# A change to a kernel

A Trainium2 kernel in raw Bass. Each change is traced through the code before it is run; then its result is given, and at the end why.

## The inputs

From the reference program:

~~~python
D_MODEL = 1024
BATCH = 1
SEQ = 256
DEPTH = 2
CHUNK = 64
N_BRANCH = 4
W_BRANCH = 512
LRU_HEADS = 8
LRU_BLOCK = W_BRANCH // LRU_HEADS
LRU_CONV = 4
LRU_C = 8.0
SWA_HEADS = 8
SWA_KV_HEADS = 2
SWA_HEAD_DIM = W_BRANCH // SWA_HEADS
SWA_WINDOW = 128
SWA_PREV_CHUNKS = SWA_WINDOW // CHUNK - 1
ROPE_THETA = 10000.0
MLSTM_HEADS = 4
MLSTM_HEAD_DIM = W_BRANCH // MLSTM_HEADS
CONV_WIDTH = 31
D_FF = 2816
FFN_RESIDUAL = 0.5
PLE_DIM = 256
N_NORMS = 4
LN_EPS = 1e-5
DEEPNORM_ALPHA = (2 * DEPTH) ** 0.25
DEEPNORM_BETA = (8 * DEPTH) ** -0.25
MASK_VALUE = -1e30
_COLS = (W_BRANCH, W_BRANCH,
         SWA_HEADS * SWA_HEAD_DIM, SWA_KV_HEADS * SWA_HEAD_DIM, SWA_KV_HEADS * SWA_HEAD_DIM,
         W_BRANCH, W_BRANCH, W_BRANCH, W_BRANCH, MLSTM_HEADS, MLSTM_HEADS,
         W_BRANCH, W_BRANCH,
         N_BRANCH * D_MODEL)
SPLIT_POINTS = tuple(int(c) for c in np.cumsum(_COLS)[:-1])
N_IN = int(sum(_COLS))
MLSTM_F_COL = SPLIT_POINTS[9]
~~~

The reference program's inputs, by name, type and shape:

~~~text
x: float32 [1, 256, 1024]
p: float32 [2, 1, 256, 256]
ln_g: float32 [2, 4, 1024]
ln_b: float32 [2, 4, 1024]
ffn_w_in: float32 [2, 2, 1024, 5632]
ffn_w_out: float32 [2, 2, 2816, 1024]
w_in: float32 [2, 1024, 8968]
b_in: float32 [2, 8968]
conv_w: float32 [2, 4, 512]
conv_b: float32 [2, 512]
w_rg: float32 [2, 2, 8, 64, 64]
b_rg: float32 [2, 2, 512]
lru_lambda: float32 [2, 512]
sinks: float32 [2, 8]
dw_w: float32 [2, 31, 512]
dw_b: float32 [2, 512]
cln_g: float32 [2, 512]
cln_b: float32 [2, 512]
w_br: float32 [2, 4, 512, 1024]
w_out: float32 [2, 1024, 1024]
ple_w: float32 [2, 256, 1024]
ple_gate_w: float32 [2, 1024, 1024]
ple_gate_b: float32 [2, 1024]
~~~

## The kernel

This version passes the check below. Parts that the changes do not touch are left out, as marked.

~~~python
from contextlib import ExitStack
import numpy as np
import concourse.bass as bass
from concourse import mybir
F32 = mybir.dt.float32
F32R = mybir.dt.float32r
ALU = mybir.AluOpType
ACT = mybir.ActivationFunctionType
AX_X = mybir.AxisListType.X
P = 128
DEPTH = 2
T = 256
TT = T // P
D = 1024
KD = D // P
DFF = 2816
NFF = DFF // 256
W = 512
KW = W // P
NB = 4
L = 64
NCH = T // L
PAD = L
TAPS = 31
LTAPS = 4
HEADS_C = 4
ALPHA = float((2 * DEPTH) ** 0.25)
EPS = 1e-5
MASKED = -1e30
RING = 3
SLOT = 2048
A_X, A_Y, B_Q, B_K, B_V = 0, 512, 1024, 1536, 1664
C_Q, C_K, C_V, C_O, C_I, C_F = 1792, 2304, 2816, 3328, 3840, 3844
D_A, D_G, GATES = 3848, 4360, 4872
N_IN = 8968
GROUPS = [D_G, D_A, A_X, A_Y, C_Q, C_K, C_V, C_O, B_Q, "kv"]
ORDER = [0, 2, 1, 3]
STEP_SLOT = (0, 1, 0, 1)
CONV_OPS = TAPS * KW
BY_TOKENS = [(0, 0), (0, 1), (1, 0), (1, 1)]
BY_COLUMNS = [(0, 0), (1, 0), (0, 1), (1, 1)]
FFN_CHUNKS = 3 * NFF
AT_FFN1 = 0
AT_IN = AT_FFN1 + FFN_CHUNKS
AT_STEP = AT_IN + 2 * len(GROUPS)
AT_OUT = AT_STEP + 3 * 2 * NB
AT_FFN2 = AT_OUT + 4
AT_PW = AT_FFN2 + FFN_CHUNKS
AT_PG = AT_PW + 1
CHUNKS = AT_PG + 4
PC_IN = 0
PC_K2 = 70
PC_CW, PC_CB, PC_RG, PC_LAM = 72, 88, 92, 100
PC_DB, PC_CG, PC_CLB = 104, 108, 112
ROWS0 = 116
PC_DW = 116
PC_G = PC_DW + TAPS * KW
PC_B = PC_G + 32
PCN = PC_B + 32
K_ID, K_TRI, K_ROT, K_COS, K_SIN, K_SEL, K_ONE = 0, 128, 256, 384, 640, 896, 1408
K_N = K_ONE + 256
def bias_col(off):
    return PC_IN + (off // P if off < C_I else 30 + (off - D_A) // P)
# ... lines 64 to 81 left out
def build(nc, x, p, ln_g, ln_b, ffn_w_in, ffn_w_out, w_in, b_in, conv_w, conv_b, w_rg, b_rg,
# ... lines 83 to 85 left out
    with ctx:
        def sb(name, shape, dt=F32):
            return ctx.enter_context(nc.sbuf_tensor(name, shape, dt))
        def sem(name):
            return ctx.enter_context(nc.semaphore(name))
        raw = sb("raw", [P, RING, SLOT])
        whi = sb("whi", [P, RING, SLOT], F32R)
        wlo = sb("wlo", [P, RING, SLOT], F32R)
        xtok = sb("xtok", [P, TT, D])
# ... lines 95 to 100 left out
        xhi = sb("xhi", [P, KD, PAD + T], F32R)
# ... lines 102 to 106 left out
        S = sb("S", [P, 8, 1024])
        kc = sb("kc", [P, K_N])
# ... lines 109 to 128 left out
        ones_d = sb("ones_d", [P, P])
# ... lines 130 to 134 left out
        def s4(i):
            return S[:, i, :].rearrange("p (m t) -> p m t", m=KW)
# ... lines 137 to 144 left out
        PT = S[:, 4:6, :].rearrange("p a (h j) -> p a h j", h=8)
# ... lines 146 to 149 left out
        ps = ctx.enter_context(nc.psum_tensor("ps", [P, 8, 512], F32))
        ident = kc[:, K_ID:K_ID + P]
        raw_full = [sem(f"raw_full{i}") for i in range(RING)]
# ... lines 153 to 167 left out
        chunk_used = sem("chunk_used")
# ... lines 169 to 171 left out
        ident_in = sem("ident_in")
# ... lines 173 to 220 left out
        pg_done = sem("pg_done")
# ... lines 222 to 242 left out
        var_made = sem("var_made")
        vec_step = sem("vec_step")
        vw_made = sem("vw_made")
        whi_made = sem("whi_made")
        wlo_made = sem("wlo_made")
        xT_made = sem("xT_made")
        x_in = sem("x_in")
        xhat_T = sem("xhat_T")
        xhat_made = sem("xhat_made")
        xhi_made = sem("xhi_made")
        xlo_made = sem("xlo_made")
        xtok_made = sem("xtok_made")
        z_made = sem("z_made")
        zs_made = sem("zs_made")
        phi = bhi[:, 0, 0:2, :]
        plo = blo[:, 0, 0:2, :]
        block = ctx.enter_context(nc.Block())
        @block.sync
        def _(sp):
            def chunk(c, src, shape, j=0):
                slot = c % RING
                if not (isinstance(j, int) and c < RING):
                    sp.wait_ge(wlo_made, RING * j + (c - RING + 1))
                n = int(np.prod(shape))
                dst = raw[:, slot, 0:n]
                if len(shape) == 2:
                    dst = dst.rearrange("p (k n) -> p k n", k=shape[0])
                elif len(shape) == 3:
                    dst = dst.rearrange("p (k u n) -> p k u n", k=shape[0], u=shape[1])
                for u in range(2):
                    a = (slice(None), slice(None), u) if len(shape) == 3 else \
                        (slice(None), slice(u * shape[0] // 2, (u + 1) * shape[0] // 2))
                    sp.dma_start(dst[a], src[a]).then_inc(raw_full[slot], 16)
            def tiles(w, k0, kn, c0, cn):
                return w.rearrange("(k p) n -> p k n", p=P)[:, k0:k0 + kn, c0:c0 + cn]
            def ffn(c0, l, f):
                win = ffn_w_in[l, f].rearrange("(k p) (u n) -> p k u n", p=P, u=2)
                wout = ffn_w_out[l, f].rearrange("(k p) n -> p k n", p=P)
                def gate_up(c, j, kk, jj=0):
                    chunk(c, win[:, 4 * kk:4 * kk + 4, :, bass.ts(j, 256)], (4, 2, 256), jj)
                gate_up(c0, 0, 0)
                gate_up(c0 + 1, 0, 1)
                gate_up(c0 + 2, 1, 0)
                gate_up(c0 + 3, 1, 1)
                chunk(c0 + 4, wout[:, 0:2, :], (2, 1024))
                with sp.Fori(1, NFF - 1) as j:
                    gate_up(c0 + 2, j + 1, 0, j)
                    gate_up(c0 + 3, j + 1, 1, j)
                    chunk(c0 + 4, wout[:, bass.ts(j, 2), :], (2, 1024), j)
                chunk(c0 + 32, wout[:, 2 * (NFF - 1):2 * NFF, :], (2, 1024))
            for t in range(TT):
                sp.dma_start(xtok[:, t, :], x[0, P * t:P * t + P, :]).then_inc(x_in, 16)
            sp.dma_start(kc[:, K_ID:K_ID + P], consts[:, K_ID:K_ID + P]).then_inc(ident_in, 16)
            for l in range(DEPTH):
                base = l * CHUNKS
                ffn(base + AT_FFN1, l, 0)
                for g, off in enumerate(GROUPS):
                    for kk in range(2):
                        c = base + AT_IN + 2 * g + kk
# ... lines 302 to 314 left out
                    for cg in range(2):
                        chunk(c, tiles(w_out[l], 4 * kk, 4, cg * W, W), (4, W))
                        c += 1
                ffn(base + AT_FFN2, l, 1)
                chunk(base + AT_PW, tiles(ple_w[l], 0, 2, 0, D), (2, D))
                c = base + AT_PG
                for kk in range(2):
                    for cg in range(2):
                        chunk(c, tiles(ple_gate_w[l], 4 * kk, 4, cg * W, W), (4, W))
                        c += 1
            sp.wait_ge(xtok_made, 8 * DEPTH - 1)
            sp.dma_start(out[0, 0:P, :], xtok[:, 0, :]).then_inc(out_done, 16)
            for h in range(2):
                sp.wait_ge(last_made, h + 1)
                sp.dma_start(out[0, P:T, W * h:W * h + W], xtok[:, 1, W * h:W * h + W]).then_inc(out_done, 16)
            sp.wait_ge(out_done, 48)
        @block.gpsimd
        def _(pool):
            step = [0]
            def link(ins):
                step[0] += 1
                ins.then_inc(pool_step, 1)
                pool.wait_ge(pool_step, step[0])
            def load_gb(l, i):
                for dst, src in ((g_bc, ln_g), (b_bc, ln_b)):
                    pool.dma_start(dst[:, :], src[l, i:i + 1, :].to_broadcast([P, D])).then_inc(gb_in, 16)
            def load_layer(l):
                for par in range(2):
                    a = 64 * par
                    pool.dma_start(
                        wbd[a:a + 64, :, a:a + 64],
                        w_rg[l].rearrange("g (m q) i j -> q i (g m) j", q=2)[par]).then_inc(lay_in, 16)
                pool.dma_start(wif[:, :, :], w_in[l].rearrange("(k p) n -> p k n", p=P)[:, :, C_I:C_I + 8]).then_inc(lay_in, 16)
                pool.dma_start(bif[:, :], b_in[l:l + 1, C_I:C_I + 8].rearrange("o (g h) -> (o h) g", g=2),
                               allow_slow_non_contiguous=True).then_inc(lay_in, 16)
                pool.dma_start(cvb[:, :], b_in[l:l + 1, C_V:C_V + W].to_broadcast([P, W])).then_inc(lay_in, 16)
                pool.dma_start(bvb[:, :], b_in[l:l + 1, B_V:B_V + P].to_broadcast([P, P])).then_inc(lay_in, 16)
                pool.dma_start(snk[:, :], sinks[l:l + 1, :].to_broadcast([P, 8])).then_inc(lay_in, 16)
            nc.gpsimd.memset(xhi[:, :, 0:PAD].bitcast(F32), 0.0)
            nc.gpsimd.memset(xlo[:, :, 0:PAD].bitcast(F32), 0.0)
            nc.gpsimd.memset(half[:, :], -0.5)
            nc.gpsimd.memset(ones_d[:, :], 1.0 / W)
            link(nc.gpsimd.memset(wbd[:, :, :], 0.0))
            for l in range(DEPTH):
                prow = S[:, 2 + 3 * l:5 + 3 * l, 0:P]
                def row(tile, a, n, src):
                    pool.dma_start(prow[a:a + n, tile, :], src.rearrange("(r c) -> r c", c=P)).then_inc(rows_in[l], 16)
                row(0, PC_IN, 30, b_in[l, 0:C_I])
                row(0, PC_IN + 30, 40, b_in[l, D_A:N_IN])
# ... lines 364 to 376 left out
                row(2, 32, 32, ln_b[l].rearrange("n c -> (n c)"))
            pool.dma_start(kc[:, K_ID + P:], consts[:, K_ID + P:]).then_inc(consts_in, 16)
            load_gb(0, 0)
            load_layer(0)
            for l in range(DEPTH):
                for i in range(4):
# ... lines 383 to 395 left out
                    for t in range(TT if nn < 4 * DEPTH - 1 else 1):
                        pool.wait_ge(xhat_made, 3 * nn + 2 * t + 1)
                        link(nc.gpsimd.tensor_tensor(xtok[:, t, :], r[:, t, :], g_bc[:, :], ALU.mult))
                        ins = nc.gpsimd.tensor_tensor(xtok[:, t, :], xtok[:, t, :], b_bc[:, :], ALU.add)
                        ins.then_inc(xtok_made, 1)
                    if nn < 4 * DEPTH - 1:
                        pool.wait_ge(xtok_made, 2 * (nn + 1))
                        if i == 0:
                            pool.wait_ge(sc_made, l + 1)
# ... lines 405 to 409 left out
        def _(act):
            made = [0]
            step = [0]
            def link(ins):
                step[0] += 1
                ins.then_inc(act_step, 1)
                act.wait_ge(act_step, step[0])
            def hi(c, j=0, kv=False):
                slot = c % RING
                act.wait_ge(raw_full[slot], 32 * (c // RING + 1) + 32 * j)
                if c >= RING:
                    act.wait_ge(chunk_used, c - RING + 1 + RING * j)
                if kv:
                    src = raw[:, slot, 0:1024].rearrange("p (k n) -> p k n", k=4)
                    dst = whi[:, slot, 0:1536].rearrange("p (k n) -> p k n", k=4)
                    for h in range(2):
                        for u in range(2):
                            nc.scalar.copy(dst[:, :, 128 * h + 64 * u:128 * h + 64 * u + 64],
                                           src[:, :, 64 * h:64 * h + 64])
                    nc.scalar.copy(dst[:, :, 256:384], src[:, :, 128:256]).then_inc(whi_made, 1)
                else:
                    nc.scalar.copy(whi[:, slot, :], raw[:, slot, :]).then_inc(whi_made, 1)
            def his(upto, kv=()):
                while made[0] < min(upto, DEPTH * CHUNKS):
                    hi(made[0], kv=made[0] in kv)
                    made[0] += 1
            def ffn(c0, n0, middle=None):
                def group(n, c, par, j=0):
                    act.wait_ge(gate0_done, n + 1)
                    nc.scalar.activation(sil[:, 0, :], ps[:, 0, 0:256], ACT.Silu).then_inc(silu_made, 1)
                    act.wait_ge(chunk_used, c + 1 + RING * j)
                    nc.scalar.activation(sil[:, 1, :], ps[:, 1, 0:256], ACT.Silu).then_inc(silu_made, 1)
                    act.wait_ge(h_made, 2 * n + 2)
                    nc.scalar.copy(hhi[:, par, :, :], hf[:, :, :]).then_inc(hhi_made, 1)
                his(c0 + 4)
                c = made[0]
                group(n0, c0 + 1, 0)
                if middle is not None:
                    middle()
                with act.Fori(0, (NFF - 1) // 2) as j:
                    for u in range(2):
                        hi(c + 3 * u, 2 * j)
                        hi(c + 3 * u + 1, 2 * j)
                        group(2 * j + (n0 + 1 + u), c0 + 3 + 3 * u, (1 + u) % 2, 2 * j)
                        hi(c + 3 * u + 2, 2 * j)
                made[0] += FFN_CHUNKS - 3
            def split_x(n, l=None, i=None):
                for b in range(4):
                    act.wait_ge(xhat_T, 4 * n + b + 1)
                    if l is None:
                        ins = nc.scalar.copy(xhi[:, 2 * b:2 * b + 2, PAD:PAD + T],
                                             ps[:, 2 + b, :].rearrange("p (k t) -> p k t", k=2))
                    else:
                        for k in (2 * b, 2 * b + 1):
                            g = PC_G + 8 * i + k
                            ins = nc.scalar.activation(xhi[:, k, PAD:PAD + T],
                                                       ps[:, 2 + b, 256 * (k % 2):256 * (k % 2) + 256], ACT.Identity,
                                                       scale=pc[:, l, g:g + 1], bias=pc[:, l, g + 32:g + 33])
                    ins.then_inc(xhi_made, 1)
            def evac(l, dst, func, col, bank, signal, tiles=KW):
                for m in range(tiles):
                    ins = nc.scalar.activation(dst[:, m, :], ps[:, bank + m // 2, 256 * (m % 2):256 * (m % 2) + 256],
                                               func, bias=pc[:, l, col + m:col + m + 1])
                ins.then_inc(signal, 1)
            def flat(bank, n):
                return ps[:, bank:bank + n, :].rearrange("p a b -> p (a b)")
            his(1)
            split_x(0)
            for l in range(DEPTH):
                base = l * CHUNKS
                kv = (base + AT_STEP - 2, base + AT_STEP - 1)
                ffn(base + AT_FFN1, 2 * l * NFF)
                his(base + AT_IN + 3)
                if l == 0:
# ... lines 484 to 488 left out
                def group(g):
                    his(base + AT_IN + 2 * g + 4, kv)
                    act.wait_ge(chunk_used, base + AT_IN + 2 * g + 2)
                    his(base + AT_IN + 2 * g + 5, kv)
                group(0)
# ... lines 494 to 533 left out
                for s in range(8):
# ... lines 535 to 564 left out
                    if s == 5:
# ... lines 566 to 572 left out
                        ins.then_inc(bD_made, 1)
                        act.wait_ge(chunk_used, base + AT_STEP + 12)
                        act.wait_ge(bD_made, l + 1)
                        nc.scalar.copy(bhi[:, 1, :, :], s4(1)).then_inc(bhi_made, 1)
                for h in range(2):
                    act.wait_ge(prod_made, 8 * l + 7 + h)
                    nc.scalar.copy(xhi[:, 4 * h:4 * h + 4, PAD:PAD + T], merged[:, 4 * h:4 * h + 4, :]).then_inc(mhi_made, 1)
                    his(base + AT_OUT + 2 + h)
                his(base + AT_FFN2 + 3)
                split_x(4 * l + 2, l, 1)
                def embed():
                    act.wait_ge(pT_made, l + 1)
                    nc.scalar.copy(phi, S[:, 3, 512:1024].rearrange("p (k t) -> p k t", k=2)).then_inc(phi_made, 1)
                ffn(base + AT_FFN2, (2 * l + 1) * NFF, embed)
                his(base + AT_PW + 3)
                split_x(4 * l + 3, l, 2)
                his(base + CHUNKS)
                for a, (t, c) in enumerate(BY_COLUMNS):
                    act.wait_ge(z_made, 4 * l + a + 1)
                    z = S[:, 5 + t, W * c:W * c + W]
                    nc.scalar.activation(z, z, ACT.Sigmoid).then_inc(zs_made, 1)
                    if a == 0:
                        his(base + CHUNKS + 1)
                    if a == 2:
                        his(base + CHUNKS + 2)
                if l + 1 < DEPTH:
                    his(base + CHUNKS + 3)
                    split_x(4 * l + 4, l, 3)
        @block.vector
        def _(dve):
            made = [0]
            step = [0]
            def link(ins):
                step[0] += 1
                ins.then_inc(vec_step, 1)
                dve.wait_ge(vec_step, step[0])
            def lo(c, j=0, kv=False):
                slot = c % RING
                dve.wait_ge(whi_made, c + 1 + RING * j)
                if kv:
                    src = raw[:, slot, 0:1024].rearrange("p (k n) -> p k n", k=4)
                    high = whi[:, slot, 0:1536].rearrange("p (k n) -> p k n", k=4)
                    dst = wlo[:, slot, 0:1536].rearrange("p (k n) -> p k n", k=4)
                    for a, b, w in [(0, 0, 64), (64, 0, 64), (128, 64, 64), (192, 64, 64), (256, 128, 128)]:
                        ins = nc.vector.tensor_tensor(dst[:, :, a:a + w], src[:, :, b:b + w],
                                                      high[:, :, a:a + w].bitcast(F32), ALU.subtract)
                    ins.then_inc(wlo_made, 1)
                else:
                    nc.vector.tensor_tensor(wlo[:, slot, :], raw[:, slot, :], whi[:, slot, :].bitcast(F32),
                                            ALU.subtract).then_inc(wlo_made, 1)
            def los(upto, kv=()):
                while made[0] < min(upto, DEPTH * CHUNKS):
                    lo(made[0], kv=made[0] in kv)
                    made[0] += 1
            def ffn(c0, n0, middle=None):
                def group(n, par):
                    if not (isinstance(n, int) and n == 0):
                        dve.wait_ge(hlo_made, n)
                    for q in range(2):
                        dve.wait_ge(silu_made, 2 * n + q + 1)
                        nc.vector.scalar_tensor_tensor(hf[:, q, :], sil[:, q, :], 0.5, ps[:, q, 256:512],
                                                       ALU.mult, ALU.mult).then_inc(h_made, 1)
                    dve.wait_ge(hhi_made, n + 1)
                    nc.vector.tensor_tensor(hlo[:, par, :, :], hf[:, :, :], hhi[:, par, :, :].bitcast(F32),
                                            ALU.subtract).then_inc(hlo_made, 1)
                los(c0 + 4)
                c = made[0]
                group(n0, 0)
                if middle is not None:
                    middle()
                with dve.Fori(0, (NFF - 1) // 2) as j:
                    for u in range(2):
                        lo(c + 3 * u, 2 * j)
                        lo(c + 3 * u + 1, 2 * j)
                        group(2 * j + (n0 + 1 + u), (1 + u) % 2)
                        lo(c + 3 * u + 2, 2 * j)
                made[0] += FFN_CHUNKS - 3
            def make_xT(n, l=None, i=None):
                def low(b):
                    nc.vector.tensor_tensor(xlo[:, 2 * b:2 * b + 2, PAD:PAD + T], xT[:, 2 * b:2 * b + 2, :],
                                            xhi[:, 2 * b:2 * b + 2, PAD:PAD + T].bitcast(F32),
                                            ALU.subtract).then_inc(xlo_made, 1)
                for b in range(4):
                    dve.wait_ge(xhi_made, 4 * n + b + 1)
                    if l is None:
                        ins = nc.vector.tensor_copy(wide[:, W * b:W * b + W], ps[:, 2 + b, :])
                    else:
                        for k in (2 * b, 2 * b + 1):
                            g = PC_G + 8 * i + k
                            ins = nc.vector.tensor_scalar(xT[:, k, :], ps[:, 2 + b, 256 * (k % 2):256 * (k % 2) + 256],
                                                          pc[:, l, g:g + 1], pc[:, l, g + 32:g + 33], ALU.mult, ALU.add)
                    ins.then_inc(xT_made, 1)
                    dve.wait_ge(xT_made, 4 * n + b + 1)
                    low(b)
            def half_of(a, t, c):
                return a[:, t, W * c:W * c + W]
            def norm(l, i, quarters, upto):
                nn = 4 * l + i
                if nn == 0:
                    dve.wait_ge(x_in, 32)
                else:
                    dve.wait_ge(xtok_made, 2 * nn)
                def normalise(t):
                    dve.wait_ge(rstd_made, 2 * nn + t + 1)
                    for c in range(1 + t):
                        part = r[:, t, :] if t == 0 else half_of(r, t, c)
                        nc.vector.tensor_scalar(part, part, mv[:, t, 0:1], rstd[:, t:t + 1],
                                                ALU.subtract, ALU.mult).then_inc(xhat_made, 1)
                for a, (t, c, make) in enumerate(quarters):
                    make()
                    ins = nc.vector.bn_stats(stats[:, t, c, :], half_of(r, t, c))
                    if c == 1:
                        link(ins)
                        nc.vector.bn_aggr(mv[:, t, :], stats[:, t, :, :].rearrange("p a b -> p (a b)")).then_inc(var_made, 1)
                    if a == 2:
                        normalise(0)
                normalise(1)
                los(upto)
                if nn < 4 * DEPTH - 1:
                    make_xT(nn + 1, l, i)
            def residual(t, c, acc):
                link(nc.vector.scalar_tensor_tensor(half_of(r, t, c), half_of(xtok, t, c), ALPHA, acc,
                                                    ALU.mult, ALU.add))
            def ffn_quarters(n, last_chunk):
                def make(a, t, c):
                    if a < 3:
                        dve.wait_ge(down_done, 3 * n + a + 1)
                    else:
                        dve.wait_ge(chunk_used, last_chunk + 1)
                    residual(t, c, ps[:, 4 + 2 * t + c, :])
                return [(t, c, lambda a=a, t=t, c=c: make(a, t, c)) for a, (t, c) in enumerate(BY_TOKENS)]
            def log1p(t, s, e, q, pl, between=None):
                link(nc.vector.tensor_scalar(s, e, 2.0, None, ALU.add))
                link(nc.vector.reciprocal(q, s))
                link(nc.vector.tensor_tensor(s, e, q, ALU.mult))
                link(nc.vector.tensor_tensor(q, s, s, ALU.mult))
                link(nc.vector.tensor_scalar(pl, q, 1.0 / 15, None, ALU.mult))
                if between is not None:
                    between()
                for k in (13, 11, 9, 7, 5, 3):
                    link(nc.vector.scalar_tensor_tensor(pl, pl, 1.0 / k, q, ALU.add, ALU.mult))
                link(nc.vector.scalar_tensor_tensor(t, pl, 1.0, s, ALU.add, ALU.mult))
# ... lines 715 to 728 left out
            def branch_low(slot, src, count):
                dve.wait_ge(bhi_made, count)
                nc.vector.tensor_tensor(blo[:, slot, :, :], src, bhi[:, slot, :, :].bitcast(F32),
                                        ALU.subtract).then_inc(blo_made, 1)
            def merged_low(l, h):
                dve.wait_ge(mhi_made, 2 * l + h + 1)
                nc.vector.tensor_tensor(xlo[:, 4 * h:4 * h + 4, PAD:PAD + T], merged[:, 4 * h:4 * h + 4, :],
                                        xhi[:, 4 * h:4 * h + 4, PAD:PAD + T].bitcast(F32),
                                        ALU.subtract).then_inc(mlo_made, 1)
                los(l * CHUNKS + AT_OUT + 2 + h)
            def parameters():
                for l in range(DEPTH):
                    dve.wait_ge(prow_T, l + 1)
                    nc.vector.tensor_copy(pc[:, l, 0:ROWS0], ps[:, 2 + l, 0:ROWS0])
                    nc.vector.tensor_copy(pc[:, l, ROWS0:PC_G], ps[:, 2 + l, P:P + TAPS * KW])
                    nc.vector.tensor_copy(pc[:, l, PC_G:PCN], ps[:, 2 + l, 2 * P:2 * P + 64]).then_inc(pc_made, 1)
            def decay_arguments():
                dve.wait_ge(pc_made, DEPTH)
                for l in range(DEPTH):
                    lam = pc[:, l, PC_LAM:PC_LAM + 4]
                    link(nc.vector.tensor_scalar(spt[:, 0, 4 * l:4 * l + 4], lam, -1.0, None, ALU.mult))
                    link(nc.vector.tensor_scalar(spt[:, 5, 4 * l:4 * l + 4], spt[:, 0, 4 * l:4 * l + 4], 0.0, None, ALU.max))
                    ins = nc.vector.tensor_tensor(spt[:, 0, 4 * l:4 * l + 4], spt[:, 0, 4 * l:4 * l + 4], lam, ALU.max)
                    if l + 1 < DEPTH:
                        link(ins)
                    else:
                        ins.then_inc(lam_abs, 1)
            def recurrence_rates():
                dve.wait_ge(lam_exp, 1)
                log1p(spt[:, 4, :], spt[:, 2, :], spt[:, 1, :], spt[:, 3, :], spt[:, 4, :])
                link(nc.vector.tensor_scalar(spt[:, 4, :], spt[:, 4, :], 2.0, None, ALU.mult))
                link(nc.vector.tensor_tensor(spt[:, 4, :], spt[:, 4, :], spt[:, 5, :], ALU.add))
                nc.vector.tensor_scalar(lam4[:, :, :].rearrange("p l m -> p (l m)"), spt[:, 4, :], -8.0, None,
                                        ALU.mult).then_inc(lam_made, 1)
            los(1)
            make_xT(0)
            for l in range(DEPTH):
                base = l * CHUNKS
                kv = (base + AT_STEP - 2, base + AT_STEP - 1)
                ffn(base + AT_FFN1, 2 * l * NFF)
                los(base + AT_IN + 1)
                if l == 0:
                    parameters()
# ... lines 772 to 774 left out
                def group(g):
                    los(base + AT_IN + 2 * g + 4, kv)
                    dve.wait_ge(chunk_used, base + AT_IN + 2 * g + 2)
                los(base + AT_IN + 3, kv)
                dve.wait_ge(if_done, l + 1)
# ... lines 780 to 977 left out
                def mixed(a, t, c):
                    if t == 0:
                        dve.wait_ge(mix_done, 2 * l + c + 1)
                    else:
                        dve.wait_ge(chunk_used, base + AT_FFN2 - 1 + c)
                    residual(t, c, ps[:, 4 + 2 * t + c, :])
                norm(l, 1, [(t, c, lambda a=a, t=t, c=c: mixed(a, t, c)) for a, (t, c) in enumerate(BY_COLUMNS)],
                     base + AT_FFN2 + 2)
                def embed():
                    pT = S[:, 3, 512:1024]
                    dve.wait_ge(p_turned, l + 1)
                    nc.vector.tensor_copy(pT, ps[:, 2, :]).then_inc(pT_made, 1)
                    dve.wait_ge(phi_made, l + 1)
                    nc.vector.tensor_tensor(plo, pT.rearrange("p (k t) -> p k t", k=2), phi.bitcast(F32),
                                            ALU.subtract).then_inc(plo_made, 1)
                ffn(base + AT_FFN2, (2 * l + 1) * NFF, embed)
                los(base + AT_PW + 1)
                norm(l, 2, ffn_quarters(2 * l + 1, base + AT_PW - 1), base + AT_PW + 2)
                los(base + CHUNKS)
                dve.wait_ge(pb_in, 16 * (l + 1))
                def gate(a):
                    t, c = BY_COLUMNS[a]
                    if t == 0:
                        dve.wait_ge(pg_done, 2 * l + c + 1)
                    else:
                        dve.wait_ge(chunk_used, base + CHUNKS - 1 + c)
                    nc.vector.tensor_tensor(S[:, 5 + t, W * c:W * c + W], ps[:, 2 + 2 * t + c, :],
                                            S[:, 4, W * c:W * c + W], ALU.add).then_inc(z_made, 1)
                def embedded(a, t, c):
                    if a == 0:
                        gate(0)
                    if a < 3:
                        gate(a + 1)
                    if a == 0:
                        los(base + CHUNKS + 1)
                    e = S[:, 5 + t, W * c:W * c + W]
                    dve.wait_ge(zs_made, 4 * l + a + 1)
                    link(nc.vector.tensor_tensor(e, e, ps[:, 6 * t + c, :], ALU.mult))
                    residual(t, c, e)
                norm(l, 3, [(t, c, lambda a=a, t=t, c=c: embedded(a, t, c)) for a, (t, c) in enumerate(BY_COLUMNS)],
                     base + CHUNKS + 2)
            dve.wait_ge(gb_in, 32 * 4 * DEPTH)
# ... lines 1020 to 1025 left out
        def _(pe):
            xh, xl = xhi[:, :, PAD:PAD + T], xlo[:, :, PAD:PAD + T]
            def mm3(dst, a_hi, a_lo, b_hi, b_lo, start, stop):
                nc.tensor.matmul(dst, a_hi, b_hi, start=start, stop=False, skip_group_check=True)
                nc.tensor.matmul(dst, a_hi, b_lo, start=False, stop=False, skip_group_check=True)
                return nc.tensor.matmul(dst, a_lo, b_hi, start=False, stop=stop, skip_group_check=True)
            def weights(c, k, n):
                slot = c % RING
                return [w[:, slot, 0:k * n].rearrange("p (k n) -> p k n", k=k) for w in (whi, wlo)]
            def chunk_ready(c, j=0):
                pe.wait_ge(wlo_made, c + 1 + RING * j)
            def x_ready(n, k):
                pe.wait_ge(xlo_made, 4 * n + k // 2 + 1)
            def x_high(n, k):
                pe.wait_ge(xhi_made, 4 * n + k // 2 + 1)
            def fresh_chunk(c, kk, n, cols, banks, first, last, signal=None):
                chunk_ready(c)
                for pair in range(2):
                    x_high(n, 4 * kk + 2 * pair)
                    for m in range(4):
                        for k in (2 * pair, 2 * pair + 1):
                            x = xh[:, 4 * kk + k, :]
                            nc.tensor.matmul(banks[m], cols(whi, k, m), x, start=first and k == 0 and m % 2 == 0,
                                             stop=False, skip_group_check=True)
                            nc.tensor.matmul(banks[m], cols(wlo, k, m), x, start=False, stop=False, skip_group_check=True)
                for m in range(4):
                    for k in range(4):
                        if m == 0 and k % 2 == 0:
                            x_ready(n, 4 * kk + k)
                        ins = nc.tensor.matmul(banks[m], cols(whi, k, m), xl[:, 4 * kk + k, :], start=False,
                                               stop=last and k == 3, skip_group_check=True)
                    if m == 1 and signal is not None:
                        ins.then_inc(signal, 1)
                ins.then_inc(chunk_used, 1)
            def cm_chunk(c, kk, bank, bh, bl, first=True, last=True, fresh=None):
                if fresh is not None:
                    slot = c % RING
# ... lines 1063 to 1075 left out
            def tm_chunk(c, kk, kn, bank, cgs, ah, al, first, last, signal=None):
                w, v = weights(c, kn, W * len(cgs))
                for t in range(TT):
                    for i, cg in enumerate(cgs):
                        for k in range(kn):
                            ins = mm3(ps[:, bank + 2 * t + cg, :],
                                      ah(kk + k)[:, P * t:P * t + P], al(kk + k)[:, P * t:P * t + P],
                                      w[:, k, W * i:W * i + W], v[:, k, W * i:W * i + W],
                                      start=first and k == 0, stop=last and k == kn - 1)
                        if (t, cg) != (1, 1) and signal is not None:
                            ins.then_inc(signal, 1)
                ins.then_inc(chunk_used, 1)
            def tm_one(c, kk, bank, cg, signal=None, fresh=None):
                chunk_ready(c)
                w, v = weights(c, 4, W)
                for t in range(TT):
                    if t == 1 and fresh is not None:
                        x_ready(*fresh)
                    for k in range(4):
                        ins = mm3(ps[:, bank + 2 * t + cg, :], xh[:, 4 * kk + k, P * t:P * t + P],
                                  xl[:, 4 * kk + k, P * t:P * t + P], w[:, k, :], v[:, k, :],
                                  start=kk == 0 and k == 0, stop=kk == 1 and k == 3)
                    if t == 0 and signal is not None:
                        ins.then_inc(signal, 1)
                ins.then_inc(chunk_used, 1)
            def ffn(c0, n0, version, middle=None, late=None):
                def gate_up(n, c, j=0, fresh=False):
                    if fresh:
                        if n > 0:
                            pe.wait_ge(h_made, 2 * n)
                        for kk in range(2):
                            slot = (c + kk) % RING
                            fresh_chunk(c + kk, kk, version,
                                        lambda w, k, m: w[:, slot, W * k + 256 * (m % 2) + P * (m // 2):
                                                          W * k + 256 * (m % 2) + P * (m // 2) + P],
                                        [ps[:, m // 2, 256 * (m % 2):256 * (m % 2) + 256] for m in range(4)],
                                        kk == 0, kk == 1, gate0_done if kk == 1 else None)
                        return
                    for kk in range(2):
                        chunk_ready(c + kk, j)
                        w, v = [a[:, (c + kk) % RING, :].rearrange("p (k u n) -> p k u n", k=4, u=2) for a in (whi, wlo)]
                        for q in range(2):
                            if kk == 0 and not (isinstance(n, int) and n == 0):
                                pe.wait_ge(h_made, 2 * n + q - 1)
                            for u in range(2):
                                for k in range(4):
                                    ins = mm3(ps[:, q, 256 * u:256 * u + 256],
                                              w[:, k, u, P * q:P * q + P], v[:, k, u, P * q:P * q + P],
                                              xh[:, 4 * kk + k, :], xl[:, 4 * kk + k, :],
                                              start=kk == 0 and u == 0 and k == 0, stop=kk == 1 and k == 3)
                            if kk == 1 and q == 0:
                                ins.then_inc(gate0_done, 1)
                        ins.then_inc(chunk_used, 1)
                def down(n, c, par, first, last, j=0, signal=None):
                    pe.wait_ge(hlo_made, n + 1)
                    chunk_ready(c, j)
                    tm_chunk(c, 0, 2, 4, (0, 1), lambda k: hhi[:, par, k, :], lambda k: hlo[:, par, k, :],
                             first, last, signal)
                gate_up(n0, c0, fresh=True)
                if middle is not None:
                    middle()
                gate_up(n0 + 1, c0 + 2)
                down(n0, c0 + 4, 0, True, False)
                with pe.Fori(0, (NFF - 3) // 2) as j:
                    for u in range(2):
                        gate_up(2 * j + (n0 + 2 + u), c0 + 5 + 3 * u, 2 * j)
                        down(2 * j + (n0 + 1 + u), c0 + 7 + 3 * u, (1 + u) % 2, False, False, 2 * j)
                if late is not None:
                    late()
                gate_up(n0 + NFF - 1, c0 + 3 * (NFF - 1) - 1)
                down(n0 + NFF - 2, c0 + 3 * (NFF - 1) + 1, (NFF - 2) % 2, False, False)
                down(n0 + NFF - 1, c0 + FFN_CHUNKS - 1, (NFF - 1) % 2, False, True, signal=down_done)
            def turn_x(n, src):
                for t in range(TT):
                    for k in range(KD):
                        if n > 0 and (k == 0 or t == 1 and k == 4):
                            pe.wait_ge(xhat_made, 3 * (n - 1) + 1 + t + (k > 0))
                        if n > 0 and n % 4 == 0 and t == 0 and k == 4:
                            pe.wait_ge(z_made, n)
                        ins = nc.tensor.transpose(ps[:, 2 + k // 2, 256 * (k % 2) + P * t:256 * (k % 2) + P * t + P],
                                                  src[:, t, P * k:P * k + P], ident)
                        if t == 1 and k % 2 == 1:
                            ins.then_inc(xhat_T, 1)
            def parameters():
                for l in range(DEPTH):
                    prow = S[:, 2 + 3 * l:5 + 3 * l, 0:P]
                    pe.wait_ge(rows_in[l], 256)
                    nc.tensor.transpose(ps[:, 2 + l, 0:ROWS0], prow[0:ROWS0, 0, :], ident[0:ROWS0, 0:ROWS0])
                    nc.tensor.transpose(ps[:, 2 + l, P:P + TAPS * KW], prow[0:TAPS * KW, 1, :],
                                        ident[0:TAPS * KW, 0:TAPS * KW])
                    nc.tensor.transpose(ps[:, 2 + l, 2 * P:2 * P + 64], prow[0:64, 2, :],
                                        ident[0:64, 0:64]).then_inc(prow_T, 1)
            pe.wait_ge(ident_in, 16)
            pe.wait_ge(x_in, 32)
            turn_x(0, xtok)
            for l in range(DEPTH):
                base = l * CHUNKS
                nn = 4 * l
                ffn(base + AT_FFN1, 2 * l * NFF, nn, late=parameters if l == 0 else None)
                if l == 0:
                    pe.wait_ge(pc_made, DEPTH)
                turn_x(nn + 1, r)
# ... lines 1178 to 1213 left out
                def mm(dst, a, b, start=True, stop=True):
                    return nc.tensor.matmul(dst, a, b, start=start, stop=stop, skip_group_check=True)
# ... lines 1216 to 1339 left out
                def embedding_input():
                    pe.wait_ge(p_in, 16 * (l + 1))
                    for k in range(2):
                        for t in range(TT):
                            ins = nc.tensor.transpose(ps[:, 2, 256 * k + P * t:256 * k + P * t + P],
                                                      S[:, 3, 256 * t + P * k:256 * t + P * k + P], ident)
                    ins.then_inc(p_turned, 1)
                ffn(base + AT_FFN2, (2 * l + 1) * NFF, nn + 2, middle=embedding_input)
                def embedding(t):
                    w, v = weights(base + AT_PW, 2, D)
                    for cg in range(2):
                        for k in range(2):
                            ins = mm3(ps[:, 6 * t + cg, :], phi[:, k, P * t:P * t + P], plo[:, k, P * t:P * t + P],
                                      w[:, k, W * cg:W * cg + W], v[:, k, W * cg:W * cg + W], start=k == 0, stop=k == 1)
                    return ins
                chunk_ready(base + AT_PW)
                pe.wait_ge(plo_made, l + 1)
                pe.wait_ge(h_made, 2 * (2 * l + 2) * NFF)
                embedding(0)
                turn_x(nn + 3, r)
                embedding(1).then_inc(chunk_used, 1)
                for kk in range(2):
                    for cg in range(2):
                        if kk == 0:
                            x_ready(nn + 3, 2)
                        tm_one(base + AT_PG + 2 * kk + cg, kk, 2, cg, pg_done if kk == 1 else None,
                               fresh=(nn + 3, 4 + 2 * cg) if kk == 0 else None)
                if l + 1 < DEPTH:
                    turn_x(nn + 4, r)
_INS = ["x", "p", "ln_g", "ln_b", "ffn_w_in", "ffn_w_out", "w_in", "b_in", "conv_w", "conv_b", "w_rg",
        "b_rg", "lru_lambda", "sinks", "dw_w", "dw_b", "cln_g", "cln_b", "w_br", "w_out", "ple_w",
        "ple_gate_w", "ple_gate_b"]
def kernel(**inputs):
    import concourse.bacc as bacc
    from concourse.bass_utils import run_bass_kernel_spmd
    nc = bacc.Bacc("TRN2", target_bir_lowering=False, num_devices=1)
    arrays = {f"in_{n}": np.ascontiguousarray(inputs[n]) for n in _INS}
    arrays["in_consts"] = constants()
    args = [nc.dram_tensor(n, a.shape, mybir.dt.from_np(a.dtype), kind="ExternalInput").ap()
            for n, a in arrays.items()]
    out = nc.dram_tensor("out_x", (1, T, D), F32, kind="ExternalOutput").ap()
    build(nc, *args, out)
    got = run_bass_kernel_spmd(nc, [arrays], core_ids=[0])
    return got.results[0]["out_x"]
~~~

## The check

Each version is built for the chip and then run in the instruction-level simulator with its race detector on. The run must end, and the outputs must be finite and agree with the reference within bounds. A version can fail by a data race, a semaphore race, a deadlock, NaN or inf, wrong values, a read of memory that it has not written, or a refusal by the build. The simulator fills memory that was never written with NaN and refuses most reads of bytes that still belong to an earlier tile.

## Change 1, to the kernel above

~~~diff
--- before.py
+++ after.py
@@ -246,7 +246,11 @@
         whi_made = sem("whi_made")
         wlo_made = sem("wlo_made")
         xT_made = sem("xT_made")
-        x_in = sem("x_in")
+        x_in = [sem(f"x_in{t}") for t in range(TT)]
+        head_in = [sem(f"head_in{i}") for i in range(4)]
+        head_hi = sem("head_hi")
+        head_lo = sem("head_lo")
+        ones_made = sem("ones_made")
         xhat_T = sem("xhat_T")
         xhat_made = sem("xhat_made")
         xhi_made = sem("xhi_made")
@@ -261,6 +265,12 @@
         def _(sp):
             def chunk(c, src, shape, j=0):
                 slot = c % RING
+                if isinstance(j, int) and c < 2:
+                    dst = raw[:, slot, :].rearrange("p (k u n) -> p k u n", k=4, u=2)
+                    for h in range(2):
+                        for u in range(2):
+                            sp.dma_start(dst[:, 2 * h:2 * h + 2, u], src[:, 2 * h:2 * h + 2, u]).then_inc(head_in[2 * c + h], 16)
+                    return
                 if not (isinstance(j, int) and c < RING):
                     sp.wait_ge(wlo_made, RING * j + (c - RING + 1))
                 n = int(np.prod(shape))
@@ -290,9 +300,9 @@
                     gate_up(c0 + 3, j + 1, 1, j)
                     chunk(c0 + 4, wout[:, bass.ts(j, 2), :], (2, 1024), j)
                 chunk(c0 + 32, wout[:, 2 * (NFF - 1):2 * NFF, :], (2, 1024))
+            sp.dma_start(kc[:, K_ID:K_ID + P], consts[:, K_ID:K_ID + P]).then_inc(ident_in, 16)
             for t in range(TT):
-                sp.dma_start(xtok[:, t, :], x[0, P * t:P * t + P, :]).then_inc(x_in, 16)
-            sp.dma_start(kc[:, K_ID:K_ID + P], consts[:, K_ID:K_ID + P]).then_inc(ident_in, 16)
+                sp.dma_start(xtok[:, t, :], x[0, P * t:P * t + P, :]).then_inc(x_in[t], 16)
             for l in range(DEPTH):
                 base = l * CHUNKS
                 ffn(base + AT_FFN1, l, 0)
@@ -318,8 +328,8 @@
                 ffn(base + AT_FFN2, l, 1)
                 chunk(base + AT_PW, tiles(ple_w[l], 0, 2, 0, D), (2, D))
                 c = base + AT_PG
-                for kk in range(2):
-                    for cg in range(2):
+                for cg in range(2):
+                    for kk in range(2):
                         chunk(c, tiles(ple_gate_w[l], 4 * kk, 4, cg * W, W), (4, W))
                         c += 1
             sp.wait_ge(xtok_made, 8 * DEPTH - 1)
@@ -350,10 +360,10 @@
                 pool.dma_start(cvb[:, :], b_in[l:l + 1, C_V:C_V + W].to_broadcast([P, W])).then_inc(lay_in, 16)
                 pool.dma_start(bvb[:, :], b_in[l:l + 1, B_V:B_V + P].to_broadcast([P, P])).then_inc(lay_in, 16)
                 pool.dma_start(snk[:, :], sinks[l:l + 1, :].to_broadcast([P, 8])).then_inc(lay_in, 16)
+            nc.gpsimd.memset(ones_d[:, :], 1.0 / W).then_inc(ones_made, 1)
             nc.gpsimd.memset(xhi[:, :, 0:PAD].bitcast(F32), 0.0)
             nc.gpsimd.memset(xlo[:, :, 0:PAD].bitcast(F32), 0.0)
             nc.gpsimd.memset(half[:, :], -0.5)
-            nc.gpsimd.memset(ones_d[:, :], 1.0 / W)
             link(nc.gpsimd.memset(wbd[:, :, :], 0.0))
             for l in range(DEPTH):
                 prow = S[:, 2 + 3 * l:5 + 3 * l, 0:P]
@@ -416,7 +426,7 @@
                 act.wait_ge(act_step, step[0])
             def hi(c, j=0, kv=False):
                 slot = c % RING
-                act.wait_ge(raw_full[slot], 32 * (c // RING + 1) + 32 * j)
+                act.wait_ge(raw_full[slot], 32 * (c // RING + (slot == 2)) + 32 * j)
                 if c >= RING:
                     act.wait_ge(chunk_used, c - RING + 1 + RING * j)
                 if kv:
@@ -473,8 +483,23 @@
                 ins.then_inc(signal, 1)
             def flat(bank, n):
                 return ps[:, bank:bank + n, :].rearrange("p a b -> p (a b)")
-            his(1)
-            split_x(0)
+            def head(i):
+                act.wait_ge(head_in[i], 32)
+                nc.scalar.copy(whi[:, i // 2, 1024 * (i % 2):1024 * (i % 2) + 1024],
+                               raw[:, i // 2, 1024 * (i % 2):1024 * (i % 2) + 1024]).then_inc(whi_made if i % 2 else head_hi, 1)
+            def first_x(b):
+                act.wait_ge(xhat_T, b + 1)
+                nc.scalar.copy(xhi[:, 2 * b:2 * b + 2, PAD:PAD + T],
+                               ps[:, 2 + b, :].rearrange("p (k t) -> p k t", k=2)).then_inc(xhi_made, 1)
+            first_x(0)
+            head(0)
+            first_x(1)
+            head(1)
+            first_x(2)
+            head(2)
+            first_x(3)
+            head(3)
+            made[0] = 2
             for l in range(DEPTH):
                 base = l * CHUNKS
                 kv = (base + AT_STEP - 2, base + AT_STEP - 1)
@@ -591,9 +616,7 @@
                     act.wait_ge(z_made, 4 * l + a + 1)
                     z = S[:, 5 + t, W * c:W * c + W]
                     nc.scalar.activation(z, z, ACT.Sigmoid).then_inc(zs_made, 1)
-                    if a == 0:
-                        his(base + CHUNKS + 1)
-                    if a == 2:
+                    if a == 1:
                         his(base + CHUNKS + 2)
                 if l + 1 < DEPTH:
                     his(base + CHUNKS + 3)
@@ -669,7 +692,8 @@
             def norm(l, i, quarters, upto):
                 nn = 4 * l + i
                 if nn == 0:
-                    dve.wait_ge(x_in, 32)
+                    for t in range(TT):
+                        dve.wait_ge(x_in[t], 16)
                 else:
                     dve.wait_ge(xtok_made, 2 * nn)
                 def normalise(t):
@@ -760,8 +784,20 @@
                 link(nc.vector.tensor_tensor(spt[:, 4, :], spt[:, 4, :], spt[:, 5, :], ALU.add))
                 nc.vector.tensor_scalar(lam4[:, :, :].rearrange("p l m -> p (l m)"), spt[:, 4, :], -8.0, None,
                                         ALU.mult).then_inc(lam_made, 1)
-            los(1)
+            def head_low(i):
+                if i % 2 == 0:
+                    dve.wait_ge(head_hi, i // 2 + 1)
+                else:
+                    dve.wait_ge(whi_made, i // 2 + 1)
+                part = slice(1024 * (i % 2), 1024 * (i % 2) + 1024)
+                nc.vector.tensor_tensor(wlo[:, i // 2, part], raw[:, i // 2, part], whi[:, i // 2, part].bitcast(F32),
+                                        ALU.subtract).then_inc(wlo_made if i % 2 else head_lo, 1)
+            head_low(0)
+            head_low(1)
             make_xT(0)
+            head_low(2)
+            head_low(3)
+            made[0] = 2
             for l in range(DEPTH):
                 base = l * CHUNKS
                 kv = (base + AT_STEP - 2, base + AT_STEP - 1)
@@ -1000,16 +1036,18 @@
                     if t == 0:
                         dve.wait_ge(pg_done, 2 * l + c + 1)
                     else:
-                        dve.wait_ge(chunk_used, base + CHUNKS - 1 + c)
+                        dve.wait_ge(chunk_used, base + AT_PG + 2 * c + 2)
                     nc.vector.tensor_tensor(S[:, 5 + t, W * c:W * c + W], ps[:, 2 + 2 * t + c, :],
                                             S[:, 4, W * c:W * c + W], ALU.add).then_inc(z_made, 1)
                 def embedded(a, t, c):
                     if a == 0:
                         gate(0)
-                    if a < 3:
-                        gate(a + 1)
-                    if a == 0:
+                        gate(1)
+                    if a == 2:
                         los(base + CHUNKS + 1)
+                        gate(2)
+                    if a == 3:
+                        gate(3)
                     e = S[:, 5 + t, W * c:W * c + W]
                     dve.wait_ge(zs_made, 4 * l + a + 1)
                     link(nc.vector.tensor_tensor(e, e, ps[:, 6 * t + c, :], ALU.mult))
@@ -1039,8 +1077,13 @@
             def x_high(n, k):
                 pe.wait_ge(xhi_made, 4 * n + k // 2 + 1)
             def fresh_chunk(c, kk, n, cols, banks, first, last, signal=None):
-                chunk_ready(c)
+                if n > 0:
+                    chunk_ready(c)
                 for pair in range(2):
+                    if n == 0 and pair == 0:
+                        pe.wait_ge(head_lo, kk + 1)
+                    elif n == 0:
+                        chunk_ready(c)
                     x_high(n, 4 * kk + 2 * pair)
                     for m in range(4):
                         for k in (2 * pair, 2 * pair + 1):
@@ -1147,6 +1190,8 @@
                 down(n0 + NFF - 1, c0 + FFN_CHUNKS - 1, (NFF - 1) % 2, False, True, signal=down_done)
             def turn_x(n, src):
                 for t in range(TT):
+                    if n == 0:
+                        pe.wait_ge(x_in[t], 16)
                     for k in range(KD):
                         if n > 0 and (k == 0 or t == 1 and k == 4):
                             pe.wait_ge(xhat_made, 3 * (n - 1) + 1 + t + (k > 0))
@@ -1165,9 +1210,14 @@
                                         ident[0:TAPS * KW, 0:TAPS * KW])
                     nc.tensor.transpose(ps[:, 2 + l, 2 * P:2 * P + 64], prow[0:64, 2, :],
                                         ident[0:64, 0:64]).then_inc(prow_T, 1)
+            def keep_busy(count):
+                for _ in range(count):
+                    nc.tensor.matmul(ps[:, 7, 0:P], ones_d[:, :], ones_d[:, :], start=True, stop=True, skip_group_check=True)
+            pe.wait_ge(ones_made, 1)
+            keep_busy(8)
             pe.wait_ge(ident_in, 16)
-            pe.wait_ge(x_in, 32)
             turn_x(0, xtok)
+            keep_busy(8)
             for l in range(DEPTH):
                 base = l * CHUNKS
                 nn = 4 * l
@@ -1358,12 +1408,12 @@
                 embedding(0)
                 turn_x(nn + 3, r)
                 embedding(1).then_inc(chunk_used, 1)
-                for kk in range(2):
-                    for cg in range(2):
-                        if kk == 0:
-                            x_ready(nn + 3, 2)
-                        tm_one(base + AT_PG + 2 * kk + cg, kk, 2, cg, pg_done if kk == 1 else None,
-                               fresh=(nn + 3, 4 + 2 * cg) if kk == 0 else None)
+                for cg in range(2):
+                    for kk in range(2):
+                        if cg == 0:
+                            x_ready(nn + 3, 4 * kk + 2)
+                        tm_one(base + AT_PG + 2 * cg + kk, kk, 2, cg, pg_done if kk == 1 else None,
+                               fresh=(nn + 3, 4) if cg == 0 and kk == 0 else None)
                 if l + 1 < DEPTH:
                     turn_x(nn + 4, r)
 _INS = ["x", "p", "ln_g", "ln_b", "ffn_w_in", "ffn_w_out", "w_in", "b_in", "conv_w", "conv_b", "w_rg",
~~~

### Trace

1. The hunks in order.
- Semaphores: `x_in` becomes a list of two; new are `head_in[0..3]`, `head_hi`, `head_lo`, `ones_made`.
- sp `chunk`: chunks 0 and 1 are loaded as four quarter DMAs each, counted on `head_in[2 * c + h]`, with no `raw_full` increment. `ident` is loaded before x, and x increments `x_in[t]`. The ple_gate chunks go to cg-outer, kk-inner order.
- pool: the `ones_d` memset comes first and increments `ones_made`.
- act: the `raw_full` target changes; `his(1); split_x(0)` becomes `first_x`/`head` alternating; the two `his` calls in the sigmoid loop become one at a == 1.
- dve: norm waits on both `x_in`; `head_low(0..3)` surrounds `make_xT(0)`; the gate wait for t == 1 changes; gates are regrouped.
- pe: `fresh_chunk` waits differently for n == 0; `turn_x` waits `x_in[t]`; `keep_busy` writes ps bank 7; the ple gate loop is reordered with new waits.

2. Head loads. `gate_up(0,0,0)` and `gate_up(1,0,1)` pass a source of [P,4,2,256] and int jj = 0. `dst[:, 2h:2h+2, u]` is [P,2,256], the same shape as the source slice. Half h fills raw columns 1024h to 1024h+1023. Each `head_in` receives 2 x 16 = 32, and `head(i)` waits 32. Could another call take the new branch? Layer 1 has c >= CHUNKS, and loop calls carry a symbolic j with c >= 2. Every byte of raw slots 0 and 1 is covered.

3. Is the `raw_full` count right now that chunks 0 and 1 skip it? Formula: `32 * (c // RING + (slot == 2))`.
- c=2: slot 2, 0+1 = 1 chunk, 32. Only chunk 2 has arrived there.
- c=3: slot 0, 1+0, 32: the first increment on slot 0.
- c=4: slot 1, 32, also first. c=5: slot 2, 64: chunks 2 and 5. c=6: slot 0, 64: chunks 3 and 6.
- Loop: one j trip covers six chunks, two per slot, and adds 32*2. At j=1, the call with c=4 stands for chunk 10: 32+64 = 96, and slot 1 has chunks 4, 7, 10, three loads.
- For a late chunk 3m+2 the count is m+1, and for 3m or 3m+1 it is m. All match.
The next load of a slot waits on `wlo_made` for the previous occupant, whose `hi` already needed the full count, so two chunks do not mix on one semaphore.

4. Chunk 3 overwrites raw slot 0 after `wlo_made >= 1`. That increment is on `head_low(1)`. Does it cover the read in `head_low(0)`? Both are on the Vector queue, which the Trainium skill's TensorE page describes as strict FIFO; it says a held op waits on its predecessors, but FIFO issue alone is not completion. More directly, PE is irrelevant here, so the closure must come from this engine: `head_low(1)` follows `head_low(0)` on the same queue, and the PSUM page says engine-attached increments fire on completion, while the Vector page's DRAIN holds the next start until the pipe empties. The earlier op has consumed its input by then. The ACT reads of raw precede through `head_hi` and `whi_made`. Closed.

5. Head conversions. ACT: first_x(0), head(0) giving `head_hi` 1, first_x(1), head(1) giving `whi_made` 1, first_x(2), head(2) giving `head_hi` 2, first_x(3), head(3) giving `whi_made` 2. DVE waits `head_hi` 1, `whi_made` 1, then `xhi_made` 1 to 4 in `make_xT(0)`, then `head_hi` 2, `whi_made` 2. Both set `made[0] = 2`, so the next are `hi(2)` and `lo(2)`, waiting `whi_made` 3. Every half is written before it is read, in F32R tiles as before.

6. Can this start cycle? PE needs `ones_made`, `ident_in`, `x_in[0]`, `x_in[1]`, all from sp and pool with nothing in front. It finishes `turn_x(0)` without ACT or DVE. ACT needs only `xhat_T` and `head_in`. DVE needs only ACT. No cycle.

7. PE reads in `fresh_chunk` with n == 0. Chunk 0, pair 0: `head_lo >= 1`, then k = 0, 1. The column function `W * k + ...` stays below 1024, exactly the part done by `head_low(0)`. Pair 1: `chunk_ready(0)`, `wlo_made >= 1`, k = 2, 3, part 1. Chunk 1: `head_lo >= 2` comes from `head_low(2)`; then `wlo_made >= 2` from `head_low(3)`. whi is covered transitively. The xl pass comes after both pairs and keeps `x_ready`. The FFN of layer 1 passes n = 4 and takes `chunk_ready`. `cm_chunk` is partly left out, so its version argument cannot be checked there.

8. `keep_busy`: fp32 ones_d [P,P] against itself into `ps[:, 7, 0:P]`, 512 bytes within one bank, legal for TensorE. `ones_d` is a pool memset with its own increment, waited before the first matmul. Does bank 7 disturb anything? `turn_x(0)` uses banks 2 to 5, the first gate banks 0 and 1. The first `down` writes bank 7 with `start=first and k == 0` true, which overwrites and clears the bits. No other engine touches bank 7 before that in the printed start. The other memsets still precede the linked one.

9. `turn_x(0)`: tile 0 is read after `x_in[0] >= 16`, tile 1 after `x_in[1] >= 16`; each has one DMA. DVE norm 0 waits both. Splitting gives each wait an unambiguous source. `down` into banks 4 and 5 needs `hlo_made >= 1`, which is behind `make_xT(0)` on DVE.

10. The ple gate order. sp loads (cg,kk) = (0,0),(0,1),(1,0),(1,1); PE uses index `2 * cg + kk`, the same. Accumulation for cg=0: start at kk 0 in banks 2 and 4, stop at kk 1; cg=1 uses 3 and 5. Are the banks free of the transposed x, version nn+3?
- (0,0), t=0 writes bank 2 and reads blocks k 0..3: `x_ready(nn+3, 2)` is `xlo_made` 4(nn+3)+2, so the DVE and ACT reads of banks 2 and 3 are done.
- t=1 writes bank 4: fresh (nn+3, 4) gives +3, block 2 is done.
- (0,1) reads k 4..7: `x_ready(nn+3, 6)` gives +4, all done, which also frees bank 5.
- (1,0) and (1,1) need nothing more.
This could have been the missing wait; the `4 * kk + 2` argument closes it.

11. Gate counts. `pg_done` rises at t=0 of kk=1: 2l+1 for cg 0, 2l+2 for cg 1. For t=1, c=0: chunk PG+1 finished makes `chunk_used` base+AT_PG+2, the wait value. For c=1: base+AT_PG+4 = base+CHUNKS. gate(0) reads bank 2 while PE is on 4; gate(1) reads 4 while PE is on 3; gate(2) reads 3 while PE is on 5. No shared bank.

12. Ordering of gates with ACT. DVE a=0: z_made 4l+1, 4l+2, then waits zs 4l+1. ACT a=0 and a=1 sigmoid both, then `his(base+CHUNKS+2)`. That needs `chunk_used` base+CHUNKS-2 and base+CHUNKS-1, which PE reaches alone since `los(base + CHUNKS)` ran earlier, and raw loads needing `wlo_made` no more than base+CHUNKS-1. DVE a=2 `los(base+CHUNKS+1)` then needs only whi already produced without z_made 4l+3. gate(2), gate(3) follow, each before its zs wait. No cycle; for l=1 both counts are capped at DEPTH * CHUNKS.

13. `turn_x(4)` overwrites banks 2 and 3 after `xhat_made >= 10`, from `normalise(0)` in a=2, now after gate(2). Bank 2 was read by gate(0), bank 3 by gate(2). Before k == 4 it waits `z_made >= 4`, which covers gate(1) on bank 4 and the now later gate(3) on bank 5. gate(3) waits only `chunk_used` base+CHUNKS, incremented before `turn_x(4)` in PE order, so no deadlock.

14. Semaphore supply grows by eight; the full list is left out, so the total cannot be formed. Pool lines that may wait on z or gate counts are left out as well; the order and totals of `z_made` are kept.

15. No fault was found. The riskiest new access is the PE write into banks 2 to 5 in the reordered ple gate, closed by `x_ready(nn + 3, 4 * kk + 2)` with the fresh wait at t = 1; next is the late gate(3) against `turn_x(4)`, closed by `pe.wait_ge(z_made, n)`. The forecast is a pass.

Verdict before the run: it passes the check (chance of passing: 90 in 100).

### Result

The version passed the check. It also gave the right result on a Trainium2 chip.

## Why change 1 passed

A near version failed with a data race:

~~~text
PsumBankConflict: PSUM bank conflict (core 0): PE WRITE(ps) and the earlier Activation READ(ps) both use PSUM bank 4, partitions 0-31, and nothing orders them: the earlier instruction is Activation instruction #322 and engine PE is only synchronized with Activation instructions through #320.
Prior Instruction I-1431 : ACT Activation out=[dt.float32r@xhi_set+1664:[[2560, 128], [1, 256]]] in=[dt.float32@ps_set+2304:[[4096, 128], [1, 256]], dt.float32@pc_set+293:[[608, 128], [1, 1]], dt.float32@pc_set+261:[[608, 128], [1, 1]], 0] func=ActivationFunctionType.Identity  update:S[xhi_made]++1
[cut]
~~~

From that version to this one:

~~~diff
--- before.py
+++ after.py
@@ -1413,5 +1413,6 @@
                         if cg == 0:
                             x_ready(nn + 3, 4 * kk + 2)
-                        tm_one(base + AT_PG + 2 * cg + kk, kk, 2, cg, pg_done if kk == 1 else None)
+                        tm_one(base + AT_PG + 2 * cg + kk, kk, 2, cg, pg_done if kk == 1 else None,
+                               fresh=(nn + 3, 4) if cg == 0 and kk == 0 else None)
                 if l + 1 < DEPTH:
                     turn_x(nn + 4, r)
~~~

The likeliest break is the regrouped ple-gate loop. `turn_x(nn + 3, r)` puts the transposed activations in banks 2 to 5, and ACT and DVE read them out block by block. The first call, cg = 0 and kk = 0, writes bank 2 at t = 0 and bank 4 at t = 1.

`x_ready(nn + 3, 4 * kk + 2)` with kk = 0 waits for `xlo_made` of 4(nn+3)+2. That covers blocks 0 and 1, which are banks 2 and 3 only. `fresh=(nn + 3, 4) if cg == 0 and kk == 0 else None` adds, before t = 1, a wait for 4(nn+3)+3, so block 2 in bank 4 has been read by both engines. For kk = 1 the loop waits for 4(nn+3)+4, which also frees bank 5 before cg = 1 writes it.

The near version drops only the `fresh` argument. Its message names ACT #322, reading `ps_set+2304`: bank 4 starts at 2048, so this is k = 5. PE is ordered only through #320, likely k = 3, the last read of block 1.

The deciding rule is in the message, and the Trainium skill's PSUM page agrees: two engines must not be in one bank and quadrant unordered. This version also gave the right result on the chip; the near version on a chip is not run.

The trace in hindsight. Step 10 decided it: it took the ple-gate calls one by one and found that t = 1 into bank 4 needs the `fresh` wait for block 2, which is what the near version lacks. Steps 11 to 13 recount correctly for the gates and `turn_x(4)`.

Step 4 is false in "it says a held op waits on its predecessors": the Vector page says this, not the TensorE page. It is also false in "holds the next start until the pipe empties": that page says a next op that is not held starts earlier.

The result settles the semaphore supply left open in step 14, and the unprinted pool and `cm_chunk` lines as far as the check sees them. No finding rested on those lines.

To carry over. When a loop of PSUM writers is reordered over banks that other engines still read, list for each call the bank written at each t, and compare it with the block count that the preceding wait covers. A wait that covers the operands read by the call need not cover the bank it overwrites.
